# A change to a kernel

A Trainium2 kernel in raw Bass. Each change is traced through the code before it is run; then its result is given, and at the end why.

## The inputs

From the reference program:

~~~python
D_MODEL = 1024
BATCH = 1
SEQ = 256
DEPTH = 2
DEC_BATCH = 8
DEC_SEQ = 1
PAST_LEN = 2048
PAGE_SIZE = 128
HEAD_DIM = 64
MIX_WIDTH = D_MODEL
X_HEADS = 4
X_WIDTH = X_HEADS * HEAD_DIM
TOK_WIDTH = MIX_WIDTH - X_WIDTH
N_MEM = 256
M_HEADS = 8
M_HEAD_DIM = TOK_WIDTH // M_HEADS
CONV_W = 4
MLSTM_CHUNK = 64
N_Q = TOK_WIDTH // HEAD_DIM
N_KV = 4
GROUP = N_Q // N_KV
KV_WIDTH = N_KV * HEAD_DIM
CMP_STRIDE = 16
CMP_LEN = 2 * CMP_STRIDE
SLC_BLOCK = 64
N_SEL = 16
WINDOW = 512
Q_BLOCK = 128
D_FF = 2816
N_EXPERTS = 8
TOP_K = 2
E_FF = 7 * D_MODEL // 4
N_A = (DEPTH + 1) // 2
N_B = DEPTH // 2
A_IN = 4 * TOK_WIDTH + 2 * M_HEADS + X_WIDTH
B_IN = TOK_WIDTH + 6 * KV_WIDTH + 3 * N_Q + X_WIDTH
RMS_EPS = 1e-6
NEG = -1e30
BIG = 1e9
kernel_name = 'hybrid_mlstm_nsa_memory_decoder_step'
~~~

The reference program's inputs, by name, type and shape:

~~~text
x_prompt: float32 [1, 256, 1024]
x_sample: float32 [8, 1, 1024]
cache_mem_k: float32 [2, 8, 256, 4, 64]
cache_mem_v: float32 [2, 8, 256, 4, 64]
state_mlstm_C: float32 [1, 8, 8, 96, 96]
state_mlstm_n: float32 [1, 8, 8, 96]
state_mlstm_m: float32 [1, 8, 8]
state_mlstm_conv: float32 [1, 8, 3, 1536]
cache_nsa: float32 [1, 160, 128, 4, 4, 64]
cache_nsa_win: float32 [1, 8, 512, 2, 4, 64]
page_table: int32 [8, 16]
mem_prompt: float32 [1, 256, 1024]
norm_mix: float32 [2, 1024]
norm_mem: float32 [2, 1024]
norm_ffn: float32 [2, 1024]
norm_final: float32 [1024]
w_mem_kv: float32 [2, 1024, 512]
w_in_a: float32 [1, 1024, 3344]
b_gate_a: float32 [1, 16]
conv_a: float32 [1, 4, 1536]
head_norm_a: float32 [1, 768]
w_in_b: float32 [1, 1024, 2596]
b_gate_b: float32 [1, 36]
w_cmp1: float32 [1, 2, 2048, 64]
w_cmp2: float32 [1, 2, 64, 64]
pe_cmp: float32 [1, 2, 32, 64]
w_out: float32 [2, 1024, 1024]
w_ffn_gu: float32 [1, 1024, 5632]
w_ffn_d: float32 [1, 2816, 1024]
w_router: float32 [1, 1024, 8]
w_moe_gu: float32 [1, 8, 1024, 3584]
w_moe_d: float32 [1, 8, 1792, 1024]
~~~

## The kernel

This version passes the check below. Parts that the changes do not touch are left out, as marked.

~~~python
from contextlib import ExitStack
import numpy as np
import concourse.bass as bass
from concourse import mybir
F32 = mybir.dt.float32
F32R = mybir.dt.float32r
I32 = mybir.dt.int32
ALU = mybir.AluOpType
ACT = mybir.ActivationFunctionType
AX = mybir.AxisListType
P = 128
D = 1024
KT = D // P
TP, TS = 256, 8
NT = TP + TS
HD = 64
MH, MD = 8, 96
TOK = MH * MD
NQ, NKV, GRP = 12, 4, 3
NMEM = 256
XH = 4
# ... lines 22 to 26 left out
CST = 16
NSEG = PAST // CST
NCMP = NSEG - 1
NBLK = PAST // 64
NSEL = 16
EPS = 1e-6
FAR = 1e30
SLOPES = [float(np.float32(2.0) ** np.float32(-8.0 * (h + 1) / NQ)) for h in range(NQ)]
RING = 3
# ... lines 36 to 44 stand in the diff
    "proj_ev": (("woa_ev", 8), ("bq_ev", 6), ("bkv_ev", 9), ("wob_ev", 8)),
    "turn_ev": (("set_ev", 17), ("cvo_ev", 4), ("kd_ev", 8), ("kn_ev", 2), ("om_ev", 6), ("ur_lo", 6)),
    "once_dve": tuple((n, 1) for n in (
        "pre0", "mt_s", "bd0", "qk_done", "n_s", "bd", "hsq", "ms_q0", "ms_d0", "ms_p0", "ms_pte0", "mixm0", "u_split0",
        "bg_ev", "ms_q1", "ms_d1", "ms_p1", "ms_pte1", "mixm1", "qr_ev", "pc_d0", "pc_w", "pc_oe", "q12", "pc_d",
# ... lines 50 to 56 left out
    "once_act": (("ms_e0", 1), ("gates", 3), ("ms_e1", 1), ("pc_e0", 1), ("pc_te", 1), ("pc_e", 1),
# ... lines 58 to 67 left out
GUC, GUJ, GUK = 448, 4, 2
# ... lines 69 to 121 left out
def _cmp_prompt_arrays():
# ... lines 123 to 125 left out
    bias = -np.where(d >= 0, d, FAR) * np.array(SLOPES)[:, None]
# ... lines 127 to 132 left out
def bc(ap, axis, n):
    v = ap.unsqueeze(axis)
    shape = list(v.shape)
    shape[axis] = n
    return v.broadcast_to(tuple(shape))
def chunk_list(I):
# ... lines 139 to 143 left out
    def std(name, read, w, c0, c1, kt=KT):
        add(name, read, (0, P, (kt, c1 - c0), kview(w, c0, c1)))
    wa, wb, wo, wm = I["w_in_a"][0], I["w_in_b"][0], I["w_out"], I["w_mem_kv"]
    std("mkv0", ("mkv_mm", 2), wm[0], 0, 512)
    std("gxa", ("g_mm", 3), wa, 3072, 3344)
    for c in range(8):
        read = (("qk_mm", 4 * c + 4), ("v_mm", 3 * (c - 4) + 3), ("o_mm", 4 * (c - 6) + 4))[(c >= 4) + (c >= 6)]
        std(("q", "k", "v", "o")[c // 2] + str(c % 2), read, wa, 384 * c, 384 * c + 384)
    for m in range(4):
        sl = slice(256 * m, 256 * m + 256)
# ... lines 154 to 156 left out
    for j in range(DFF // 256):
        gu = I["w_ffn_gu"][0]
        add(f"gu{j}", ("ff_mm", 2 * j + 2), (0, P, (KT, 256), kview(gu, 256 * j, 256 * j + 256)),
            (KT * 256, P, (KT, 256), kview(gu, DFF + 256 * j, DFF + 256 * j + 256)))
# ... lines 161 to 171 stand in the diff
class Ring:
    def __init__(self, ch):
        self.at, loads = {}, [0] * RING
        for n, (name, _, dmas) in enumerate(ch):
# ... lines 176 to 178 left out
def build(nc, I, O):
    ctx = ExitStack()
    with ctx:
# ... lines 182 to 189 left out
        def S(name):
            name = STAGE.get(name, (name,))[0]
            if name not in sems:
                sems[name] = ctx.enter_context(nc.semaphore(name))
            return sems[name]
        def done(name, n=1):
            sem, before = STAGE.get(name, (name, 0))
            return S(sem), before + n
        bank = [ctx.enter_context(nc.psum_tensor(f"bank{i}", [P, 512], F32)) for i in range(8)]
# ... lines 199 to 216 left out
        uT, uT_r = sb_split("uT", [P, KT, NT])
# ... lines 218 to 222 left out
        mkv = sb("mkv", [P, 2, 512])
        mkT = sb("mkT", [P, 2, NMEM])
        xq = sb("xq", [P, 2, NT])
        mixm = sb("mixm", [P, 2, NT])
        small = sb("small", [P, 512])
# ... lines 228 to 230 left out
        def area(*shape, base=arena):
            n = int(np.prod(shape[1:]))
            a = top[0]
            top[0] += n
            assert top[0] <= nfree, (top[0], nfree)
            v = base[0:shape[0], a:a + n]
            if len(shape) > 2:
                names = "abcd"[:len(shape) - 1]
                v = v.rearrange(f"p ({' '.join(names)}) -> p {' '.join(names)}",
                                **{x: s for x, s in zip(names[:-1], shape[1:-1])})
            return v
# ... lines 242 to 250 left out
        sq = area(P, KT, NT)
# ... lines 252 to 380 left out
        kvS = area(TS, 6, 256)
# ... lines 382 to 388 left out
        perow = area(32, P)
        w2 = area(HD, 2, HD)
        vcp = area(P, NKV, HD)
        kcp2 = area(P, NKV, 16)
        hconst = area(HD, 2)
        pec = area(P, 2, CST)
# ... lines 395 to 397 left out
        qT = area(P, 6, NT)
        w1 = area(P, 2, 8, 2, HD)
        b_work = place()
        mem_u_b = area(P, KT, NMEM)
        top[0] = b_work
        pm_b = area(P, 2, NMEM)
        pmT_b = area(P, 2, 2, P)
# ... lines 405 to 413 stand in the diff
        sc = area(P, 3, 2, TP)
        pT = area(P, 2, 4, P)
        cmpt = area(P, 2, 2, NQ, 16)
        assert place() <= slc0 + CST * 512
        top[0] = slc0 + CST * 512
        x_place = place()
        xts = (ring[:, 1, SLOT // 2:SLOT], uT.rearrange("p k n -> p (k n)")[:, 0:SLOT // 2], area(P, SLOT // 2))
        xt0 = xts[2][:, 0:1024].rearrange("p (k n) -> p k n", k=2)
        hb = area(HD, 2, 512)
        hs = area(P, 2, 512)
        hs, kc = hs[0:HD], hs[HD:P]
# ... lines 425 to 450 left out
        kvP = area(P, 2, 6, 256)
# ... lines 452 to 491 left out
            def link(ins, name=None, signal=True):
                if not signal:
                    return
                s = name or own
                counts[s] = counts.get(s, 0) + 1
                ins.then_inc(S(s), 1)
                eng.wait_ge(*done(s, counts[s]))
# ... lines 499 to 507 left out
        MEMPLACES = [(pm_a, pmT_a, mks_a, mvs_a, mksT_a, xqz_a, pms_a, pmsT_a),
# ... lines 509 to 516 left out
        def gate_up(mm, signal, j, low):
            c0 = (j % 2) * P
# ... lines 519 to 537 left out
        def mem_turn(pe, tr, L):
            pe.wait_ge(S("mkv_ev"), 3 * L + 2)
            for j in range(2):
                for i in range(2):
                    m = tr(bank[5][:, NMEM * j + P * i:NMEM * j + P * i + P], mkv[:, i, P * j:P * j + P], P)
            m.then_inc(S(f"mkT_mm{L}"), 1)
# ... lines 544 to 548 left out
                link(V.tensor_copy(mkv[:, i, :], bank[5 + i][:, :]), "mkv_ev")
        def mem_turn_dve(dve, link, V, L):
            dve.wait_ge(*done(f"mkT_mm{L}"))
            link(V.tensor_copy(mkT.rearrange("p j n -> p (j n)"), bank[5][:, :]), "mkv_ev")
        def mem_store(pool, store, L):
            pool.wait_ge(S("mkv_ev"), 3 * L + 2)
# ... lines 555 to 558 left out
        def mem_load(pool, load, L):
# ... lines 560 to 562 left out
            mks, mvs = MEMPLACES[L][2:4]
            load("ld_mks", mks, I["cache_mem_k"][L].rearrange("b (p r) h d -> p b r (h d)", r=2))
            load("ld_mvs", mvs, I["cache_mem_v"][L].rearrange("b (p r) h d -> p b r (h d)", r=2))
        def mem_attend(pe, mm, tr, L, between=None):
            pm, pmT, mks, mvs, mksT, xqz, pms, pmsT = MEMPLACES[L]
            o = 8 * L
            def scores(n):
                h, i = n // 2, n % 2
                r = slice(64 * (h % 2), 64 * (h % 2) + 64)
                if n >= 2:
                    pe.wait_ge(S("ma_e"), o + n - 1)
                mm(bank[n % 2][:, 0:NMEM], xq[r, h // 2, P * i:P * i + P], mkT[r, h // 2, :]).then_inc(S("ma_s"), 1)
            def turn(n):
                pe.wait_ge(S("ma_p"), o + n + 1)
                if n >= 2:
                    pe.wait_ge(S("ma_pt"), o + n - 1)
                for t in range(2):
                    m = tr(bank[2 + n % 2][:, P * t:P * t + P], pm[:, n % 2, P * t:P * t + P], P)
                m.then_inc(S("ma_t"), 1)
            def values(n):
                h = n // 2
                pe.wait_ge(S("ma_pt"), o + n + 1)
                if n >= 2:
                    pe.wait_ge(S("ma_oe"), o + n - 1)
                for t in range(2):
                    m = mm(bank[4 + n % 2][:, 0:P], mkv[:, t, 256 + P * (h // 2):256 + P * (h // 2) + P],
                           pmT[:, n % 2, t, :], t == 0, t == 1)
                m.then_inc(S("ma_o"), 1)
# ... lines 591 to 599 left out
            pe.wait_ge(S("ld_mks"), 16 * L + 16)
            pe.wait_ge(*done(f"ms_q{L}"))
            pe.wait_ge(S("ma_oe"), o + 8)
            def turn_keys(b):
                if b >= 2:
                    pe.wait_ge(S("ms_k"), o + b - 1)
                for j in range(2):
                    for r in range(2):
                        m = tr(bank[b % 2][:, 256 * j + P * r:256 * j + P * r + P], mks[:, b, r, P * j:P * j + P], P)
                m.then_inc(S("ms_t"), 1)
            turn_keys(0)
            for b in range(TS):
                if b + 1 < TS:
                    turn_keys(b + 1)
                pe.wait_ge(S("ms_k"), o + b + 1)
# ... lines 615 to 617 left out
                m.then_inc(S("ms_s"), 1)
# ... lines 619 to 621 left out
            pe.wait_ge(S("ms_k"), o + 8)
# ... lines 623 to 626 left out
            pe.wait_ge(S("ld_mvs"), 16 * L + 16)
# ... lines 628 to 634 left out
        def mem_attend_dve(dve, link, V, L):
            pm, pmT, mks, mvs, mksT, xqz, pms, pmsT = MEMPLACES[L]
            o = 8 * L
            st = small[:, 0:64]
# ... lines 639 to 642 left out
            def maximum(n):
                dve.wait_ge(S("ma_s"), o + n + 1)
                link(V.tensor_reduce(st[:, 4 * (n % 2):4 * (n % 2) + 1], bank[n % 2][:, 0:NMEM], AX.X, ALU.max, negate=True), "ma_mx")
            def out(n):
                h, i = n // 2, n % 2
                r = slice(64 * (h % 2), 64 * (h % 2) + 64)
                dve.wait_ge(S("ma_o"), o + n + 1)
                link(V.tensor_copy(mixm[r, h // 2, P * i:P * i + P], bank[4 + n % 2][r, 0:P]), "ma_oe")
            maximum(0)
            maximum(1)
            for n in range(8):
                dve.wait_ge(S("ma_e"), o + n + 1)
                link(V.reciprocal(st[:, 4 * (n % 2) + 2:4 * (n % 2) + 3], st[:, 4 * (n % 2) + 1:4 * (n % 2) + 2]))
                link(V.tensor_scalar(pm[:, n % 2, :], pm[:, n % 2, :], st[:, 4 * (n % 2) + 2:4 * (n % 2) + 3], None, ALU.mult), "ma_p")
                dve.wait_ge(S("ma_t"), o + n + 1)
                link(V.tensor_copy(pmT[:, n % 2, :, :].rearrange("p t n -> p (t n)"), bank[2 + n % 2][:, 0:256]), "ma_pt")
# ... lines 659 to 663 left out
            for i in range(4):
                dve.wait_ge(S("ms_s"), o + 2 * i + 2)
                link(V.tensor_copy(pms[:, 2 * i:2 * i + 2, :].rearrange("p b n -> p (b n)"), bank[4 + i][0:XH, :]))
            mx, sm = small[0:XH, 64:72], small[0:XH, 72:80]
# ... lines 668 to 676 left out
            ov = bank[1][:, 0:32].rearrange("p (b c) -> p b c", b=TS)
            for h in range(XH):
                r = slice(64 * (h % 2), 64 * (h % 2) + 64)
                link(V.tensor_copy(mixm[r, h // 2, TP:NT], ov[r, :, 2 * (h // 2) + h % 2]), f"mixm{L}" if h == XH - 1 else None)
        def mem_attend_act(act, link, f, L):
            pm, pmT, mks, mvs, mksT, xqz, pms, pmsT = MEMPLACES[L]
            o = 8 * L
            st = small[:, 0:64]
            for n in range(8):
                act.wait_ge(S("ma_mx"), o + n + 1)
                if n >= 2:
                    act.wait_ge(S("ma_t"), o + n - 1)
                link(f(pm[:, n % 2, :], bank[n % 2][:, 0:NMEM], ACT.Exp, bias=st[:, 4 * (n % 2):4 * (n % 2) + 1],
                       accum_out=st[:, 4 * (n % 2) + 1:4 * (n % 2) + 2]), "ma_e")
            for b in range(TS):
                act.wait_ge(S("ms_t"), o + b + 1)
                if b >= 2:
                    act.wait_ge(S("ms_s"), o + b - 1)
# ... lines 695 to 700 stand in the diff
            mem_project(mm, w, 1, 0)
# ... lines 702 to 729 stand in the diff
            for k in range(KT):
                mm(bank[2][0:TS, 64:100], uT[:, k, TP:NT], w[:, k, 0:36], k == 0, k == KT - 1)
            for c in range(3):
# ... lines 733 to 744 stand in the diff
                    pe.wait_ge(*done("kd_ev", n - 1))
# ... lines 746 to 762 stand in the diff
            compress_prompt_pe(pe, mm, tr)
            pe.wait_ge(*done("qr_ev"))
            compress_keys(pe, mm, 0)
            compress_values(pe, mm, 0)
            pe.wait_ge(*done("kd_ev", 8))
            pe.wait_ge(S("kve"), 1)
            for i in range(2):
                for h in range(NQ):
                    r, a = slice(64 * (h % 2), 64 * (h % 2) + 64), 16 * (NQ * i + h)
                    m = mm(bank[5 + h % 2][:, a:a + 15], qT[r, h // 2, P * i:P * i + P], kcp2[r, h // GRP, 0:15])
# ... lines 773 to 778 left out
            for r in range(GRP):
                for a in range(8):
                    m = mm(bank[5 + r][:, HD * a:HD * a + HD], pcT3[32 * r:32 * r + 15, a, :], vcp[32 * r:32 * r + 15, a % 4, :])
            m.then_inc(S("pc_o"), 1)
            pe.wait_ge(*done("pc_oe"))
            def scores(n):
                h, i = n // 2, n % 2
                g, nk, r = h // GRP, P * (i + 1), slice(64 * (h % 2), 64 * (h % 2) + 64)
                q = qT[r, h // 2, P * i:P * i + P]
                if n:
                    pe.wait_ge(S("ps"), n)
                if n >= 2:
                    pe.wait_ge(S("p_oe"), n - 1)
                mm(bank[5][:, 0:nk], q, kdup[r, 0, g, 0:nk])
                mm(bank[5][:, TP:TP + nk], q, kdup[r, 1, g, 0:nk]).then_inc(S("p_s"), 1)
# ... lines 794 to 802 left out
            def values(n):
                h, i = n // 2, n % 2
                g = h // GRP
                pe.wait_ge(S("p_te"), n + 1)
                if n + 1 < 2 * NQ:
                    pe.wait_ge(S("ps"), n + 2)
                for br in range(2):
                    for t in range(i + 1):
                        m = mm(bank[5][:, HD * br:HD * br + HD], pT[:, n % 2, 2 * br + t, :],
                               kvP[:, t, 3 + 2 * br, HD * g:HD * g + HD], t == 0, t == i)
                m.then_inc(S("p_o"), 1)
# ... lines 814 to 824 left out
            for j in range(6):
# ... lines 826 to 829 left out
                m.then_inc(S("om_mm"), 1)
# ... lines 831 to 840 left out
            m.then_inc(S("pct"), 1)
# ... lines 842 to 847 left out
            def turn(n):
                b, c, j, keys = key_rows(n)
                if n % 10 == 0:
                    pe.wait_ge(S(f"ld_g{b % 3}"), 256 * (b // 3 + 1))
                if n % 10 == 8:
                    pe.wait_ge(S(f"ld_win{b % 2}"), 16 * (b // 2 + 1))
                if n >= 2:
                    pe.wait_ge(S("kt_e"), n - 1)
                for r in range(4):
                    m = tr(bank[n % 2][:, P * r:P * r + P], keys[:, r, :], P)
                m.then_inc(S("kt_t"), 1)
            def scores_s(b):
# ... lines 860 to 931 left out
            for m_ in range(KT):
# ... lines 933 to 936 left out
                c0 = (m_ % 2) * P
# ... lines 938 to 940 left out
                m.then_inc(S("wob_mm"), 1)
# ... lines 942 to 949 left out
            for n in range(6):
# ... lines 951 to 954 left out
                m.then_inc(S("ur_mm"), 1)
# ... lines 956 to 1040 left out
            for i in range(3):
# ... lines 1042 to 1044 left out
                m.then_inc(S("xr_mm"), 1)
# ... lines 1046 to 1055 left out
        def piece(t, o, r):
            q, j = t // 2 % 2, t % 2
            src = bank[t % 2][HD * o:HD * o + HD, :].rearrange("p (n i r) -> p r i n", i=8, r=2)[:, r, :, :]
            dst = flat(t)[HD * r:HD * r + HD, :].rearrange("p (i g n) -> p i g n", i=8, g=NKV)
            return dst[:, :, 2 * j + o, 32 * q:32 * q + 32], src
        def piece0(n, o, r):
            kd, j = n // 2, n % 2
            src = bank[n % 2][HD * o:HD * o + HD, 0:TP].rearrange("p (n i r) -> p r i n", i=8, r=2)[:, r, :, :]
            dst = xt0[HD * r:HD * r + HD, kd, :].rearrange("p (i g n) -> p i g n", i=8, g=NKV)
# ... lines 1065 to 1082 left out
        def compress_pe(pe, mm, tr, beside):
            def turn(t):
                c, h, kd = phase(t)
                q, j = t // 2 % 2, t % 2
                if t % 8 == 0:
                    pe.wait_ge(S(f"ld_c{h}"), 128 * c)
                for part in range(2):
                    pe.wait_ge(S(f"xe{part}"), 4 + t - 1)
                for n in range(4):
                    a = 256 * kd + P * j
                    m = tr(bank[t % 2][:, P * n:P * n + P], gat[:, h, 4 * q + n, a:a + P], P)
                m.then_inc(S("ct"), 1)
# ... lines 1095 to 1122 left out
        def compress_keys(pe, mm, c):
# ... lines 1124 to 1129 left out
            mm(bank[7][0:HD, 0:NKV * nv], w2[:, 0, :], hs[:, 0, 0:NKV * nv]).then_inc(S("kv2"), 1)
# ... lines 1131 to 1219 left out
        def compress_act(act, link, f, beside):
            for t in range(STEPS):
# ... lines 1222 to 1224 left out
                for r in range(2):
                    link(f(*piece(t, 0, r), ACT.Copy), "xe0", r == 1)
# ... lines 1227 to 1231 left out
                beside(t)
            compress_second(act, link, f, TS, 0)
            compress_second(act, link, f, TS, 1)
        def compress_gelu(act, link, f, c):
            nv = (TP // CST if c == 0 else NSEG) - 1
            for kd in range(2):
                act.wait_ge(S("hs"), 2 * c + kd + 1)
                o = hs[:, kd, 0:NKV * nv]
                link(f(o, o, ACT.Gelu_apprx_tanh, bias=hconst[:, kd:kd + 1]), "ge" if kd else None)
        def layer_b_dve(dve, link, V, norm):
            dve.wait_ge(S("ma_o"), 8)
# ... lines 1243 to 1276 stand in the diff
            q4 = qrow.rearrange("p (g r d) -> p g r d", g=NKV, r=GRP)
            for br in range(2):
                link(V.tensor_tensor(qprod.rearrange("p (g r d) -> p g r d", g=NKV, r=GRP), q4,
                                     bc(kvS[:, 2 + 2 * br, :].rearrange("p (g d) -> p g d", g=NKV), 2, GRP), ALU.mult))
                link(V.tensor_reduce(new_s[:, br, :], qprod.rearrange("p (h d) -> p h d", h=NQ), AX.X, ALU.add, negate=True))
# ... lines 1282 to 1291 left out
            bias, seen = cmpt[:, 0, :, :, 0:15], cmpt[:, 1, :, :, 0:15]
            mp, lp = (small[:, a:a + 24].rearrange("p (i h) -> p i h", i=2) for a in (192, 216))
            for o in range(2):
                src = bank[5 + o][:, 0:384].rearrange("p (i h n) -> p i h n", i=2, h=NQ)
# ... lines 1296 to 1310 left out
            def spread_queries(h):
                g = h // GRP
                src = qT[64 * (h % 2):64 * (h % 2) + 64, h // 2, TP:NT]
                link(V.tensor_copy(q12[:, :, g, h], src))
                link(V.tensor_copy(qblk[64 * (g % 2):64 * (g % 2) + 64, :, g // 2, h], src), "q12" if h == NQ - 1 else None)
# ... lines 1316 to 1324 left out
            def weigh(n):
                h, i = n // 2, n % 2
                s2 = small[:, 128 + 8 * (n % 4) + 2:128 + 8 * (n % 4) + 4]
                dve.wait_ge(S("p_e"), n + 1)
                link(V.reciprocal(s2, s2))
                link(V.tensor_tensor(s2, s2, gp[:, i, NQ + h:36:NQ], ALU.mult))
            def out(n):
                h, i = n // 2, n % 2
                b0 = 128 + 8 * (n % 4)
                o = oP[:, i, HD * h:HD * h + HD]
                dve.wait_ge(S("p_o"), n + 1)
                for br in range(2):
                    link(V.scalar_tensor_tensor(o, bank[5][:, HD * br:HD * br + HD], small[:, b0 + 2 + br:b0 + 3 + br], o,
                                                ALU.mult, ALU.add), "p_oe" if br else None)
# ... lines 1339 to 1351 left out
            for j in range(6):
                dve.wait_ge(*done("om_mm", j + 1))
# ... lines 1354 to 1356 left out
            mx, p_ = small[0:NQ, 160:168], pc[:, :, 0:NCMP]
# ... lines 1358 to 1372 left out
            dve.wait_ge(*done("pct"))
# ... lines 1374 to 1440 left out
            def low_part(c, e):
# ... lines 1442 to 1446 left out
                V.tensor_tensor(unit_low(c), unit_slot(c), unit_high(c), ALU.subtract).then_inc(S("m_sp"), 1)
            for m_ in range(KT):
                dve.wait_ge(*done("wob_mm", m_ + 1))
# ... lines 1450 to 1510 left out
            def low_hidden(e, g):
                first, n = TURNS[g]
                dve.wait_ge(S("m_th"), e * GUJ + (g + 1))
                V.tensor_tensor(hT_e[:, 1, first:first + n, :].rearrange("p k n -> p (k n)"), bank[6 + g % 2][:, 0:P * n],
                                hT_e[:, 0, first:first + n, :].rearrange("p k n -> p (k n)"), ALU.subtract).then_inc(S("m_tl"), 1)
# ... lines 1516 to 1543 left out
            def weigh_y(i):
                rows = P if i < 2 else TS
                dve.wait_ge(*done("xr_mm", i + 1))
# ... lines 1547 to 1552 left out
            def scale_y(i):
# ... lines 1554 to 1557 left out
                link(V.reciprocal(r, r), f"f_rc{i}")
# ... lines 1559 to 1567 left out
            scale_y(2)
        def layer_b_act(act, link, f, root):
            root(3, NT)
            act.wait_ge(*done("bg_ev"))
# ... lines 1572 to 1578 stand in the diff
            link(f(scp[:, :, :, 0:15], scp[:, :, :, 0:15], ACT.Exp), "pc_e0")
            act.wait_ge(*done("pc_t"))
            for i in range(2):
                link(f(pcT3[:, 4 * i:4 * i + 4, :].rearrange("p a q -> p (a q)"), bank[6 + i][0:96, :], ACT.Copy),
                     "pc_te" if i else None)
            def expo(n):
# ... lines 1585 to 1587 left out
                for br in range(2):
                    s_ = sc[:, n % 3, br, 0:nk]
                    link(f(s_, s_, ACT.Exp, bias=small[:, b0 + br:b0 + 1 + br], accum_out=small[:, b0 + 2 + br:b0 + 3 + br]),
                         "p_e" if br else None)
            def turned(n):
                nk = P * (n % 2 + 1)
                act.wait_ge(S("p_t"), n + 1)
                if n >= 2:
                    act.wait_ge(S("p_o"), n - 1)
                link(f(pT[:, n % 2, :, :].rearrange("p (a t) n -> p a (t n)", a=2)[:, :, 0:nk],
                       bank[6][:, :].rearrange("p (a k) -> p a k", a=2)[:, :, 0:nk], ACT.Copy), "p_te")
# ... lines 1599 to 1621 left out
            def high_part(c, e):
# ... lines 1623 to 1625 left out
                f(unit_high(c), unit_slot(c), ACT.Copy).then_inc(S("m_hi"), 1)
# ... lines 1627 to 1631 left out
            for n in range(6):
                i, cols = n // 2, slice(512 * (n % 2), 512 * (n % 2) + 512)
                b_ = bank[(4, 5, 0, 1, 6, 7)[n]]
                act.wait_ge(*done("ur_mm", n + 1))
# ... lines 1636 to 1649 left out
            def high_hidden(e, g):
                first, n = TURNS[g]
                act.wait_ge(S("m_tr"), e * GUJ + (g + 1))
                f(hT_e[:, 0, first:first + n, :].rearrange("p k n -> p (k n)"), bank[6 + g % 2][:, 0:P * n], ACT.Copy).then_inc(S("m_th"), 1)
# ... lines 1654 to 1696 left out
        def layer_b_pool(pool, load, store):
# ... lines 1698 to 1711 left out
            pool.wait_ge(*done("bkv_ev", 9))
# ... lines 1713 to 1721 left out
            pool.wait_ge(*done("mixm1"))
# ... lines 1723 to 1736 left out
            def low_pooled(e):
                for c in POOLED:
                    pool.wait_ge(S("m_hi"), e * UNITS + c + 1)
                    nc.gpsimd.tensor_tensor(unit_low(c), unit_slot(c), unit_high(c), ALU.subtract).then_inc(S("m_sq"), 1)
# ... lines 1741 to 1770 left out
        def moe_load(sp):
            def load(c, e):
                s = c % USLOTS
                if c < 4 * GUJ:
                    half, u, part = c // 8, c // 4 % 2, c % 4
                    a = EFF * u + 2 * GUC * half
                    src = I["w_moe_gu"][0, e].rearrange("(k p) c -> p k c", p=P)[:, GUK * part:GUK * part + GUK, a:a + 2 * GUC]
                else:
                    first, n = DOWN0[c - 4 * GUJ], DOWNK[c - 4 * GUJ]
                    src = I["w_moe_d"][0, e].rearrange("(k p) c -> p k c", p=P)[:, first:first + n, :]
                sp.dma_start(unit_slot(c), src).then_inc(S(f"mw{s}"), 16)
# ... lines 1782 to 1817 left out
        def _(sp):
# ... lines 1819 to 1827 left out
            def load(n):
# ... lines 1829 to 1833 left out
                for off, parts, dims, src in dmas:
                    k = int(np.prod(dims))
                    sp.dma_start(ring[0:parts, s, off:off + k].rearrange("p (k c) -> p k c", k=dims[0]), src)\
                      .then_inc(S(f"w_in{s}"), 16)
            first_late = len(chunks) - 3
            assert first_late % RING == 2
# ... lines 1840 to 1846 stand in the diff
                    if b:
                        sp.wait_ge(S("ct"), 4 + 16 * (b - 1) + 8 * half + 8)
                    for l in range(8):
                        sp.dma_start(gat[:, half, l, :], page_rows(numbers[8 * half + l], 0)).then_inc(S(f"ld_c{half}"), 16)
# ... lines 1851 to 1879 left out
        def _(pe):
            def got(name):
                s, loaded = ring_at.at[name]
                pe.wait_ge(S(f"w_in{s}"), loaded)
                return slot_view(name)
            def mm(out, lhsT, rhs, first=True, last=True, **kw_):
                return nc.tensor.matmul(out, lhsT, rhs, start=first, stop=last, **kw_)
            def tr(out, in_, n):
                return nc.tensor.transpose(out, in_, ident[0:n, 0:n])
# ... lines 1889 to 1923 left out
            pe.wait_ge(S("mkv_ev"), 3)
# ... lines 1925 to 1935 left out
            for t in range(16):
# ... lines 1937 to 1940 left out
                c0 = (t % 4) * MD
# ... lines 1942 to 1955 left out
            for t in range(MH):
# ... lines 1957 to 1962 left out
                c0 = (t % 4) * MD
# ... lines 1964 to 1990 left out
            def scores(h):
                q, k_ = qk[:, h, :], qk[:, MH + h, :]
                if h >= 2:
                    pe.wait_ge(S("hp"), h - 1)
                mm(s_bank[h % 2][:, 0:TP], k_[:, 0:P], q[:, 0:TP])
                mm(s_bank[h % 2][:, TP:384], k_[:, P:TP], q[:, P:TP])
                mm(m_bank[h % 2][:, 0:TP], sel8[0:MH, h, :], ab[:, 5, :])
                mm(m_bank[h % 2][0:MD, TP:2 * TP], sel8[0:MH, h, 0:MD], ab[:, 6, :]).then_inc(S("sc_mm"), 1)
                if h:
                    pe.wait_ge(S("kw_ev"), h)
                tr(bank[5][:, 0:MD], k_[:, 0:P], MD)
                tr(bank[5][:, MD:2 * MD], k_[:, P:TP], MD).then_inc(S("kt_mm"), 1)
# ... lines 2003 to 2055 left out
            def out_first():
                pe.wait_ge(S("ma_pt"), 8)
# ... lines 2058 to 2090 left out
        def _(dve):
# ... lines 2092 to 2192 left out
            def weigh(h):
                dve.wait_ge(S("wd_x"), h + 1)
                if h >= 2:
                    dve.wait_ge(S("nd_mm"), h - 1)
                s_ = sw[:, h % 2, :]
                link(V.tensor_tensor(s_, wdec[:, h % 2, :], s_bank[h % 2][:, 0:384], ALU.mult))
                link(V.tensor_tensor(s_[:, 0:P], s_[:, 0:P], tri, ALU.mult), signal=False)
                link(V.tensor_tensor(s_[:, TP:384], s_[:, TP:384], tri, ALU.mult), "sw")
                dve.wait_ge(S("kt_mm"), h + 1)
                if h >= 2:
                    dve.wait_ge(S("c_mm"), h - 1)
                link(V.tensor_scalar(kw[:, h % 2, 0, :], bank[5][:, 0:MD], bT[:, 0, MH + h:MH + h + 1], None, ALU.mult), signal=False)
                link(V.tensor_scalar(kw[:, h % 2, 1, :], bank[5][:, MD:2 * MD], bT[:, 1, MH + h:MH + h + 1], None, ALU.mult), "kw_ev")
# ... lines 2206 to 2280 left out
            def piece(n):
# ... lines 2282 to 2284 left out
                if n < DFF // P:
                    c0 = (n % 2) * P
# ... lines 2287 to 2308 left out
        def _(act):
            link = chain(act, "act")
            def f(out, in_, fn, **kw_):
                return nc.scalar.activation(out, in_, fn, **kw_)
# ... lines 2313 to 2341 left out
            for n in range(6):
                act.wait_ge(*done("v_mm", n + 1))
                c, i = n // 3, n % 3
                dst = vp[:, i, 384 * c:384 * c + 384] if i < 2 else vs[:, 384 * c:384 * c + 384]
# ... lines 2346 to 2369 left out
        def _(pool):
            def load(name, dst, src, **kw_):
                pool.dma_start(dst, src, **kw_).then_inc(S(name), 16)
            stores, named = [0], {}
            def store(dst, src, name="stored"):
                pool.dma_start(dst, src).then_inc(S(name), 16)
# ... lines 2376 to 2423 left out
def kernel(**inputs):
# ... lines 2425 to 2427 left out
    arrays, I, O = {}, {}, {}
# ... lines 2429 to 2431 left out
    for name, a in laid.items():
        a = np.ascontiguousarray(a)
        arrays[f"in_{name}"] = a
        I[name] = nc.dram_tensor(f"in_{name}", a.shape, mybir.dt.from_np(a.dtype), kind="ExternalInput").ap()
# ... lines 2436 to 2440 left out
~~~

## The check

Each version is built for the chip and then run in the instruction-level simulator with its race detector on. The run must end, and the outputs must be finite and agree with the reference within bounds. A version can fail by a data race, a semaphore race, a deadlock, NaN or inf, wrong values, a read of memory that it has not written, or a refusal by the build. The simulator fills memory that was never written with NaN and refuses most reads of bytes that still belong to an earlier tile. The race detector takes semaphore waits and drains, with what follows from them, as order. Queue order serves between TensorE's matmuls and transposes, except in the row-tile case below; on another engine it does not order a compute instruction's write after an earlier compute instruction's read, whatever the distance. It also counts as data races, when nothing orders them, two engines on one PSUM bank and 32-partition quadrant, reads included; two matmuls from different row tiles of one tiling mode into one bank and quadrant; and two Pool instructions in which different Q7 cores both read or both write the same 16 partitions, the cores being counted from each operand's start partition. A wait on an engine's compute instruction covers its earlier compute instructions. Most reads of SBUF or PSUM bytes last written under another tensor's name are refused, padding included.

## Change 1, to the kernel above

~~~diff
--- before.py
+++ after.py
@@ -36,9 +36,9 @@
 SLOT = 4096
 SHARED = {
     "proj_mm": (("g_mm", 3), ("qk_mm", 16), ("v_mm", 6), ("o_mm", 8), ("woa_mm", 8),
-                ("bq_mm", 6), ("bkv_mm", 9), ("bg_mm", 3), ("wob_mm", 8)),
+                ("bg_mm", 3), ("bq_mm", 6), ("bkv_mm", 9), ("wob_mm", 8)),
     "turn_mm": (("set_mm", 17), ("cvh_mm", 1), ("cvo_mm", 4), ("bT_mm", 1), ("qks_mm", 1), ("ms_pt0", 1),
-                ("kd_mm", 8), ("kn_mm", 2), ("ms_pt1", 1), ("om_mm", 6), ("pct", 1), ("ur_mm", 6), ("xr_mm", 3)),
+                ("ms_pt1", 1), ("kd_mm", 8), ("kn_mm", 2), ("om_mm", 6), ("pct", 1), ("ur_mm", 6), ("xr_mm", 3)),
     "once_mm": (("mkT_mm0", 1), ("gb_mm", 1), ("hn_mm", 1), ("hn_bc", 8), ("ms_o0", 1), ("mkT_mm1", 1), ("ms_o1", 1), ("qr_mm", 1),
                 ("pc_s0", 1), ("pc_t", 1), ("pc_o", 1), ("im", 1), ("oc_mm", 1), ("cm_t", 1), ("cm_b", 1), ("cm_o", 1),
                 ("rt", 1), ("cum", 1)),
@@ -161,11 +161,11 @@
     for m in range(KT):
         std(f"dn{m}", ("ff_mm", DFF // P + m + 1), I["w_ffn_d"][0], P * m, P * m + P, kt=DFF // P)
     std("mkv1", ("mkv_mm", 4), wm[1], 0, 512)
+    std("gxb", ("bg_mm", 3), wb, 2304, 2596)
     for c in range(2):
         std(f"bq{c}", ("bq_mm", 3 * c + 3), wb, 384 * c, 384 * c + 384)
     for c in range(3):
         std(f"bkv{c}", ("bkv_mm", 3 * c + 3), wb, 768 + 512 * c, 1280 + 512 * c)
-    std("gxb", ("bg_mm", 3), wb, 2304, 2596)
     for m in range(4):
         std(f"wob{m}", ("wob_mm", 2 * m + 2), wo[1], 256 * m, 256 * m + 256)
     return ch
@@ -405,9 +405,9 @@
         mks_b = area(P, TS, 2, 256)
         mvs_b = area(P, TS, 2, 256)
         mksT_b = area(P, 2, 512)
-        xqz_b = area(P, TS, 2, XH)
-        pms_b = sq.rearrange("p k n -> p (k n)")[0:XH, 0:TS * NMEM].rearrange("p (b n) -> p b n", b=TS)
-        pmsT_b = area(P, TS, 2, XH)
+        xqz_b = area(P, TS, 2, 32)
+        pms_b = sq.rearrange("p k n -> p (k n)")[:, 0:2 * NMEM].rearrange("p (a n) -> p a n", a=2)
+        pmsT_b = sq.rearrange("p k n -> p (k n)")[:, 512:1024].rearrange("p (a r m) -> p a r m", a=2, r=2)
         mem_end = place()
         top[0] = b_work
         gat = ring[:, 0:RING:2, :].rearrange("p s (l d) -> p s l d", l=8)
@@ -695,6 +695,156 @@
                 link(f(mksT[:, b % 2, :], bank[b % 2][:, :], ACT.Copy), "ms_k")
             act.wait_ge(*done(f"ms_d{L}"))
             link(f(pms, pms, ACT.Exp), f"ms_e{L}")
+        def memory_pe(pe, mm, tr):
+            pm, pmT, mks, mvs, mksT, xqz, pms, pmsT = MEMPLACES[1]
+            o = 8
+            def scores(n):
+                h, i = n // 2, n % 2
+                r = slice(64 * (h % 2), 64 * (h % 2) + 64)
+                if n == 0:
+                    pe.wait_ge(S("mkv_ev"), 6)
+                if n >= 2:
+                    pe.wait_ge(S("ma_e"), o + n - 1)
+                mm(bank[3][:, NMEM * i:NMEM * i + NMEM], xq[r, h // 2, P * i:P * i + P], mkT[r, h // 2, :]).then_inc(S("ma_s"), 1)
+            def turn(n):
+                pe.wait_ge(S("ma_p"), o + n + 1)
+                if n >= 2:
+                    pe.wait_ge(S("ma_pt"), o + n - 1)
+                for t in range(2):
+                    a = NMEM * (n % 2) + P * t
+                    m = tr(bank[4][:, a:a + P], pm[:, n % 2, P * t:P * t + P], P)
+                m.then_inc(S("ma_t"), 1)
+            def values(n):
+                h = n // 2
+                pe.wait_ge(S("ma_pt"), o + n + 1)
+                if n >= 2:
+                    pe.wait_ge(S("ma_oe"), o + n - 1)
+                for t in range(2):
+                    m = mm(bank[5][:, P * (n % 2):P * (n % 2) + P], mkv[:, t, 256 + P * (h // 2):256 + P * (h // 2) + P],
+                           pmT[:, n % 2, t, :], t == 0, t == 1)
+                m.then_inc(S("ma_o"), 1)
+            def turn_keys(b):
+                if b == 0:
+                    pe.wait_ge(S("ld_mks"), 32)
+                if b >= 2:
+                    pe.wait_ge(S("ms_k"), o + b - 1)
+                for j in range(2):
+                    for r in range(2):
+                        m = tr(bank[6 + b % 2][:, 256 * j + P * r:256 * j + P * r + P], mks[:, b, r, P * j:P * j + P], P)
+                m.then_inc(S("ms_t"), 1)
+            def scores_s(b):
+                if b == 0:
+                    pe.wait_ge(*done("ms_q1"))
+                pe.wait_ge(S("ms_k"), o + b + 1)
+                for j in range(2):
+                    m = mm(bank[2][32 * (b // 2):32 * (b // 2) + 32, NMEM * (b % 2):NMEM * (b % 2) + NMEM], xqz[:, b, j, :],
+                           mksT[:, b % 2, 256 * j:256 * j + 256], j == 0, j == 1)
+                m.then_inc(S("ms_s"), 1)
+            def slot(t):
+                if 0 <= t - 2 < 8:
+                    turn(t - 2)
+                if t < 8:
+                    scores(t)
+                if 0 <= t - 3 < 8:
+                    values(t - 3)
+                if 0 <= t - 4 < TS:
+                    turn_keys(t - 4)
+                if 0 <= t - 5 < TS:
+                    scores_s(t - 5)
+                if t == 14:
+                    pe.wait_ge(*done("ms_p1"))
+                    for a in range(2):
+                        for r in range(2):
+                            m = tr(bank[3][:, P * (2 * a + r):P * (2 * a + r) + P], pms[:, a, P * r:P * r + P], P)
+                    m.then_inc(S("ms_pt1"), 1)
+            def values_s():
+                pe.wait_ge(S("ld_mvs"), 32)
+                pe.wait_ge(*done("ms_pte1"))
+                pe.wait_ge(S("ma_pt"), o + 8)
+                for b in range(TS):
+                    for j in range(2):
+                        for r in range(2):
+                            a = 32 * (b // 2) + 2 * j
+                            m = mm(bank[4][:, 4 * b + 2 * j:4 * b + 2 * j + 2], mvs[:, b, r, P * j:P * j + P],
+                                   pmsT[:, b % 2, r, a:a + 2], r == 0, r == 1)
+                m.then_inc(S("ms_o1"), 1)
+            return slot, values_s
+        def memory_dve(dve, link, V):
+            pm, pmT, mks, mvs, mksT, xqz, pms, pmsT = MEMPLACES[1]
+            o = 8
+            st = small[:, 0:64]
+            def spread_queries():
+                link(V.memset(xqz, 0.0))
+                for h in range(XH):
+                    r = slice(64 * (h % 2), 64 * (h % 2) + 64)
+                    link(V.tensor_copy(xqz[r, :, h // 2, h], xq[r, h // 2, TP:NT]), "ms_q1" if h == XH - 1 else None)
+            def maximum(n):
+                dve.wait_ge(S("ma_s"), o + n + 1)
+                link(V.tensor_reduce(st[:, 4 * (n % 2):4 * (n % 2) + 1], bank[3][:, NMEM * (n % 2):NMEM * (n % 2) + NMEM],
+                                     AX.X, ALU.max, negate=True), "ma_mx")
+            def weigh(n):
+                dve.wait_ge(S("ma_e"), o + n + 1)
+                link(V.reciprocal(st[:, 4 * (n % 2) + 2:4 * (n % 2) + 3], st[:, 4 * (n % 2) + 1:4 * (n % 2) + 2]))
+                link(V.tensor_scalar(pm[:, n % 2, :], pm[:, n % 2, :], st[:, 4 * (n % 2) + 2:4 * (n % 2) + 3], None, ALU.mult), "ma_p")
+            def turned(n):
+                dve.wait_ge(S("ma_t"), o + n + 1)
+                link(V.tensor_copy(pmT[:, n % 2, :, :].rearrange("p t n -> p (t n)"), bank[4][:, NMEM * (n % 2):NMEM * (n % 2) + NMEM]), "ma_pt")
+            def out(n):
+                h, i = n // 2, n % 2
+                r = slice(64 * (h % 2), 64 * (h % 2) + 64)
+                dve.wait_ge(S("ma_o"), o + n + 1)
+                link(V.tensor_copy(mixm[r, h // 2, P * i:P * i + P], bank[5][r, P * (n % 2):P * (n % 2) + P]), "ma_oe")
+            def slot(t):
+                mx, sm = small[:, 64:66], small[:, 66:68]
+                both = bank[2][:, :].rearrange("p (a n) -> p a n", a=2)
+                if 0 <= t - 1 < 8:
+                    weigh(t - 1)
+                if t < 8:
+                    maximum(t)
+                if 0 <= t - 2 < 8:
+                    turned(t - 2)
+                if 0 <= t - 3 < 8:
+                    out(t - 3)
+                if t == 12:
+                    dve.wait_ge(S("ms_s"), o + TS)
+                    link(V.tensor_reduce(mx, both, AX.X, ALU.max))
+                    link(V.tensor_tensor(pms, both, bc(mx, 2, NMEM), ALU.subtract), "ms_d1")
+                if t == 13:
+                    dve.wait_ge(*done("ms_e1"))
+                    link(V.tensor_reduce(sm, pms, AX.X, ALU.add))
+                    link(V.reciprocal(sm, sm))
+                    link(V.tensor_tensor(pms, pms, bc(sm, 2, NMEM), ALU.mult), "ms_p1")
+                if t == 14:
+                    dve.wait_ge(*done("ms_pt1"))
+                    link(V.tensor_copy(pmsT.rearrange("p a r m -> p (a r m)"), bank[3][:, :]), "ms_pte1")
+            def out_s():
+                dve.wait_ge(*done("ms_o1"))
+                ov = bank[4][:, 0:32].rearrange("p (b c) -> p b c", b=TS)
+                for h in range(XH):
+                    r = slice(64 * (h % 2), 64 * (h % 2) + 64)
+                    link(V.tensor_copy(mixm[r, h // 2, TP:NT], ov[r, :, 2 * (h // 2) + h % 2]), "mixm1" if h == XH - 1 else None)
+            return spread_queries, slot, out_s
+        def memory_act(act, link, f):
+            pm, pmT, mks, mvs, mksT, xqz, pms, pmsT = MEMPLACES[1]
+            o = 8
+            st = small[:, 0:64]
+            for t in range(15):
+                if t < 8:
+                    act.wait_ge(S("ma_mx"), o + t + 1)
+                    if t >= 2:
+                        act.wait_ge(S("ma_t"), o + t - 1)
+                    a = 4 * (t % 2)
+                    link(f(pm[:, t % 2, :], bank[3][:, NMEM * (t % 2):NMEM * (t % 2) + NMEM], ACT.Exp, bias=st[:, a:a + 1],
+                           accum_out=st[:, a + 1:a + 2]), "ma_e")
+                b = t - 4
+                if 0 <= b < TS:
+                    act.wait_ge(S("ms_t"), o + b + 1)
+                    if b >= 2:
+                        act.wait_ge(S("ms_s"), o + b - 1)
+                    link(f(mksT[:, b % 2, :], bank[6 + b % 2][:, :], ACT.Copy), "ms_k")
+                if t == 13:
+                    act.wait_ge(*done("ms_d1"))
+                    link(f(pms, pms, ACT.Exp), "ms_e1")
         def layer_b_pe(pe, mm, tr, got, norm):
             pe.wait_ge(S("mem_u"), 2)
             w = got("mkv1")
@@ -702,28 +852,7 @@
             norm(3, NT)
             mem_project(mm, w, 1, 1)
             pe.wait_ge(S("nrm_out"), 4)
-            for t in range(6):
-                if t % 3 == 0:
-                    w = got(f"bq{t // 3}")
-                if t >= 2:
-                    pe.wait_ge(*done("bq_ev", t - 1))
-                c0 = (t % 3) * P
-                for k in range(KT):
-                    m = mm(bank[t % 2][:, 0:NT], w[:, k, c0:c0 + P], uT[:, k, :], k == 0, k == KT - 1)
-                m.then_inc(S("bq_mm"), 1)
-            mem_turn(pe, tr, 1)
-            for n in range(9):
-                c, i = n // 3, n % 3
-                if i == 0:
-                    w = got(f"bkv{c}")
-                if n >= 3:
-                    pe.wait_ge(*done("bkv_ev", n - 2))
-                a, z = P * i, min(P * i + P, NT)
-                for k in range(KT):
-                    m = mm(bank[2 + i][0:z - a, :], uT[:, k, a:z], w[:, k, :], k == 0, k == KT - 1)
-                m.then_inc(S("bkv_mm"), 1)
             w = got("gxb")
-            pe.wait_ge(*done("bkv_ev", 9))
             for i in range(2):
                 for k in range(KT):
                     mm(bank[2 + i][:, 0:36], uT[:, k, P * i:P * i + P], w[:, k, 0:36], k == 0, k == KT - 1)
@@ -733,12 +862,30 @@
                 for k in range(KT):
                     m = mm(bank[4][0:NQ, TS * c:TS * c + TS], w[:, k, NQ * c:NQ * c + NQ], uT[:, k, TP:NT], k == 0, k == KT - 1)
             m.then_inc(S("bg_mm"), 1)
-            pe.wait_ge(S("mkv_ev"), 6)
+            pe.wait_ge(S("mkv_ev"), 5)
             for j in range(2):
                 for k in range(KT):
-                    m = mm(bank[5 + j][:, 0:NT], w[:, k, 36 + P * j:36 + P * j + P], uT[:, k, :], k == 0, k == KT - 1)
+                    m = mm(bank[6 + j][:, 0:NT], w[:, k, 36 + P * j:36 + P * j + P], uT[:, k, :], k == 0, k == KT - 1)
                 m.then_inc(S("bg_mm"), 1)
-            pe.wait_ge(*done("bq_ev", 6))
+            mem_turn(pe, tr, 1)
+            beside, values_b = memory_pe(pe, mm, tr)
+            for t in range(15):
+                if t in (0, 3):
+                    w = got(f"bq{t // 3}")
+                if t >= 6 and t % 3 == 0:
+                    w = got(f"bkv{t // 3 - 2}")
+                if t >= 2:
+                    pe.wait_ge(*(done("bq_ev", t - 1) if t < 8 else done("bkv_ev", t - 7)))
+                c0, i = (t % 3) * P, t % 3
+                a, z = P * i, min(P * i + P, NT)
+                for k in range(KT):
+                    if t < 6:
+                        m = mm(bank[t % 2][:, 0:NT], w[:, k, c0:c0 + P], uT[:, k, :], k == 0, k == KT - 1)
+                    else:
+                        m = mm(bank[t % 2][0:z - a, :], uT[:, k, a:z], w[:, k, :], k == 0, k == KT - 1)
+                m.then_inc(S("bq_mm" if t < 6 else "bkv_mm"), 1)
+                beside(t)
+            pe.wait_ge(*done("bkv_ev", 9))
             for n in range(8):
                 br, g = n // 4, n % 4
                 if n >= 2:
@@ -746,17 +893,16 @@
                 for t in range(2):
                     m = tr(bank[n % 2][0:HD, P * t:P * t + P], kvP[:, t, 2 + 2 * br, HD * g:HD * g + HD], P)
                 m.then_inc(S("kd_mm"), 1)
-            pe.wait_ge(*done("bg_ev"))
             pe.wait_ge(S("ld_w1"), 96)
-            tr(bank[3][:, 0:32], perow, 32).then_inc(S("kn_mm"), 1)
+            tr(bank[6][:, 0:32], perow, 32).then_inc(S("kn_mm"), 1)
+            values_b()
             pe.wait_ge(*done("kn_ev", 1))
             for c in range(2):
                 for i in range(CST):
-                    m = mm(bank[4][0:HD, c:c + 1], w1[:, c, i % 8, i // 8, :], pec[:, c, i:i + 1], i == 0, i == CST - 1)
+                    m = mm(bank[7][0:HD, c:c + 1], w1[:, c, i % 8, i // 8, :], pec[:, c, i:i + 1], i == 0, i == CST - 1)
             m.then_inc(S("kn_mm"), 1)
             pe.wait_ge(*done("kn_ev", 2))
-            mem_attend(pe, mm, tr, 1)
-            pe.wait_ge(*done("mixm1"))
+            pe.wait_ge(*done("kd_ev", 8))
             for t in range(6):
                 m = tr(bank[6 + t // 4][0:TS, P * (t % 4):P * (t % 4) + P], qT[:, t, TP:NT], P)
             m.then_inc(S("qr_mm"), 1)
@@ -1243,34 +1389,38 @@
             link(V.tensor_tensor(mem_u_b, memT[:, :, :], bc(gain[:, MEM1 * KT:MEM1 * KT + KT], 2, NMEM), ALU.mult), "mem_u")
             norm(3, xT[:, :, :], NT, uT[:, :, :], MIX1)
             mem_rows_dve(dve, link, V, 1)
-            for t in range(6):
-                dve.wait_ge(*done("bq_mm", t + 1))
-                link(V.tensor_scalar(qT[:, t, :], bank[t % 2][:, 0:NT], HD ** -0.5, None, ALU.mult), "bq_ev")
-            mem_turn_dve(dve, link, V, 1)
-            for n in range(9):
-                c, i = n // 3, n % 3
-                dve.wait_ge(*done("bkv_mm", n + 1))
-                dst = kvP[:, i, 2 * c:2 * c + 2, :] if i < 2 else kvS[:, 2 * c:2 * c + 2, :]
-                src = bank[2 + i][0:(P if i < 2 else TS), :].rearrange("p (a d) -> p a d", a=2)
-                link(V.tensor_copy(dst, src), "bkv_ev")
             dve.wait_ge(*done("bg_mm", 1))
             dve.wait_ge(S("ld_gbb"), 32)
             for i in range(2):
                 link(V.tensor_tensor(gp[:, i, :], bank[2 + i][:, 0:36], gbp, ALU.add))
             link(V.tensor_tensor(g8, bank[2][0:TS, 64:100], gbp[0:TS, :], ALU.add))
             link(V.tensor_tensor(g12, bank[4][0:NQ, 0:3 * TS].rearrange("p (c b) -> p c b", c=3), bc(gb12, 2, TS), ALU.add), "bg_ev")
-            dve.wait_ge(*done("bg_mm", 3))
-            link(V.tensor_scalar(xq[:, 0, :], bank[5][:, 0:NT], HD ** -0.5, None, ALU.mult))
-            link(V.tensor_scalar(xq[:, 1, :], bank[6][:, 0:NT], HD ** -0.5, None, ALU.mult))
+            for j in range(2):
+                dve.wait_ge(*done("bg_mm", j + 2))
+                link(V.tensor_scalar(xq[:, j, :], bank[6 + j][:, 0:NT], HD ** -0.5, None, ALU.mult))
+            mem_turn_dve(dve, link, V, 1)
+            spread_memory, beside, out_b = memory_dve(dve, link, V)
+            spread_memory()
+            for t in range(15):
+                if t < 6:
+                    dve.wait_ge(*done("bq_mm", t + 1))
+                    link(V.tensor_scalar(qT[:, t, :], bank[t % 2][:, 0:NT], HD ** -0.5, None, ALU.mult), "bq_ev")
+                else:
+                    c, i = t // 3 - 2, t % 3
+                    dve.wait_ge(*done("bkv_mm", t - 5))
+                    dst = kvP[:, i, 2 * c:2 * c + 2, :] if i < 2 else kvS[:, 2 * c:2 * c + 2, :]
+                    src = bank[t % 2][0:(P if i < 2 else TS), :].rearrange("p (a d) -> p a d", a=2)
+                    link(V.tensor_copy(dst, src), "bkv_ev")
+                beside(t)
             for n in range(8):
                 dve.wait_ge(*done("kd_mm", n + 1))
                 link(V.tensor_copy(kdup[0:HD, n // 4, n % 4, :], bank[n % 2][0:HD, 0:TP]), signal=False)
                 link(V.tensor_copy(kdup[HD:P, n // 4, n % 4, :], bank[n % 2][0:HD, 0:TP]), "kd_ev")
             dve.wait_ge(*done("kn_mm", 1))
-            link(V.tensor_copy(pec.rearrange("p a b -> p (a b)"), bank[3][:, 0:32]), "kn_ev")
+            link(V.tensor_copy(pec.rearrange("p a b -> p (a b)"), bank[6][:, 0:32]), "kn_ev")
+            out_b()
             dve.wait_ge(*done("kn_mm", 2))
-            link(V.tensor_copy(hconst, bank[4][0:HD, 0:2]), "kn_ev")
-            mem_attend_dve(dve, link, V, 1)
+            link(V.tensor_copy(hconst, bank[7][0:HD, 0:2]), "kn_ev")
             dve.wait_ge(*done("qr_mm"))
             link(V.tensor_copy(qrow[:, 0:512], bank[6][0:TS, :]))
             link(V.tensor_copy(qrow[:, 512:TOK], bank[7][0:TS, 0:TOK - 512]), "qr_ev")
@@ -1572,7 +1722,7 @@
             link(f(gp, gp, ACT.Sigmoid), "gates")
             link(f(g12, g12, ACT.Sigmoid), "gates")
             link(f(g8, g8, ACT.Sigmoid), "gates")
-            mem_attend_act(act, link, f, 1)
+            memory_act(act, link, f)
             compress_prompt_act(act, link, f)
             compress_gelu(act, link, f, 0)
             act.wait_ge(*done("pc_d0"))
@@ -1840,7 +1990,7 @@
             for n in range(first_late):
                 load(n)
             sp.wait_ge(S("ld_pt"), 16)
-            sp.wait_ge(*done("bg_mm", 3))
+            sp.wait_ge(*done("bkv_mm", 9))
             for b in range(TS):
                 numbers = page_numbers(b)
                 for half in range(2):
~~~

### Trace

1. The hunks, in order.
- `SHARED`: `bg_mm` moves before `bq_mm` in `proj_mm`, and `ms_pt1` moves before `kd_mm` in `turn_mm`.
- `chunk_list`: `gxb` now follows `mkv1`. The chunk count is unchanged.
- Layer-B memory places: `xqz_b` grows to 32 columns per (b, j). `pms_b` and `pmsT_b` become two [P, 512] pieces of `sq`.
- New `memory_pe`, `memory_dve` and `memory_act`: banks 2 to 7; semaphores `ma_*` and `ms_*`.
- `layer_b_pe`: the gates come first and `xq` uses banks 6 and 7. Fifteen projection slots use banks 0 and 1, each followed by `beside(t)`. `perow` goes to bank 6, the step values to bank 4, `hconst` to bank 7.
- `layer_b_dve` and `layer_b_act`: the same reordering.
- SP: the gather waits for `bkv_mm` 9 in place of `bg_mm` 3.

2. Shared counters. `done` adds the counts that stand before a name, so the listed order must be the issue order. The PE issues `bg_mm` (3), then `bq_mm` (6), then `bkv_mm` (9), then `wob_mm`, as the new list says. In `turn_mm`, `ms_pt1` is issued in slot 14, ahead of the eight `kd_mm` and two `kn_mm`, which also matches. `proj_ev` keeps `bq_ev` before `bkv_ev`, the order of the slots. These counters agree with the code.

3. Ring and gather. `gat = ring[:, 0:RING:2, ...]` uses slots 0 and 2. `first_late % RING == 2` still holds since the length is unchanged. The four `wob` chunks are last, so `first_late` is `wob1`, `wob0` sits in slot 1, `bkv2` in slot 0 and `bkv1` in slot 2. `bkv_mm` 9 covers the reads of both gather slots, and `gxb`, formerly last before `wob`, is read earlier on the PE. Closed by the new wait.

4. Step keys and values. `xqz` is zeroed over all 32 columns, then four columns are filled. `scores_s(b)` writes 32 partitions at `32 * (b // 2)` and 256 columns at `256 * (b % 2)`, so all 128 x 512 of bank 2 is written before the `both` read. Is the partial sum of an even b lost when the odd b starts in the same quadrant? The even group has ended by then, and the Trainium skill's PSUM page says that a first matmul clears bits and not data. `pmsT[:, b % 2, r, 32*(b//2)+2j ...]` picks heads 2j and 2j+1 of batch b. Indices agree.

5. Does the three-engine loop deadlock? In DVE slot t, `weigh(t-1)` needs `ma_e` of t-1, which ACT makes from `ma_mx` of t-1, issued in DVE slot t-1. ACT trip t needs `ma_t` o+t-1, which is `turn(t-2)`, issued in PE slot t before `scores(t)`. PE slot 5 `scores_s(0)` needs `ms_k` 9, from ACT trip 4, whose `ms_t` comes from PE slot 4. At the end: `scores_s(7)` in PE slot 12, `ms_d1` in DVE slot 12, `ms_e1` in ACT trip 13, `ms_p1` in DVE slot 13, turn in PE slot 14. Each need points backwards, so no cycle appears.

6. Bank 3, first trips. The lines are `mm(bank[3][:, NMEM * i:NMEM * i + NMEM], xq..., mkT...).then_inc(S("ma_s"), 1)` on the PE, `V.tensor_reduce(..., bank[3][:, NMEM * (n % 2):...])` on the DVE, and `f(pm[...], bank[3][:, NMEM * (t % 2):...], ACT.Exp ...)` on ACT. Both halves lie in one bank, on all four quadrants.
- PE slot 0: projection 0, then `scores(0)` after `mkv_ev` 6; `ma_s` becomes 9.
- PE slot 1: projection 1 into bank 1. `if t >= 2` fails, so there is no `bq_ev` wait; `got` is not called at t = 1. `turn(-1)` is skipped. `scores(1)` has neither the `n == 0` nor the `n >= 2` wait. It writes bank 3, columns 256 to 511.
- DVE slot 0: evacuates projection 0, then `maximum(0)` waits for `ma_s` 9 and reads bank 3, columns 0 to 255.
- ACT trip 0: waits for `ma_mx` 9, then reads the same columns.
Is there a path from `maximum(0)` or the exp of 0 to `scores(1)`? The PE passes no wait between `scores(0)` and `scores(1)`, so none exists. In the other direction, `maximum(0)` waits only for the increment of `scores(0)`, which does not cover `scores(1)`. The two are unordered in one bank and quadrant.

7. A middle trip, t = 5. PE projection 5 waits for `bq_ev` 4 (unit 3). `turn(3)` waits for `ma_p` o+4, that is `weigh(3)`, which stands in DVE slot 4 before `maximum(4)`. `scores(5)` waits for `ma_e` o+4, the exp of 3. From PE slot 4, `values(1)` waits only for `ma_pt` o+2. Nothing reaches `maximum(4)` or the exp of 4, both reading columns 0 to 255 of bank 3 while `scores(5)` writes columns 256 to 511. The missing order recurs and is no accident of the first trip. The older `mem_attend` wrote `bank[n % 2]`, so its two scores in flight were in separate banks.

8. Other shared banks. In bank 4, `turn(n)` waits for `ma_p` n+1 and for `ma_pt` n-1, that is `turned(n-2)`. `turned(n-1)` follows `maximum(n+1)` in DVE slot n+1, while `ma_p` of n comes before that maximum, so this copy too can meet the transpose. In bank 5, `values(n)` waits for `ma_oe` of n-2 and `ma_pt` of n; in slot n+2 `turned(n)` precedes `out(n-1)`, so `out(n-1)` is unordered with `values(n)`. Banks 6 and 7 alternate whole and keep their `ms_k` waits.

9. Tail. `perow` to bank 6 follows the copy of key 6, since `scores_s(6)` waited for its `ms_k`. Bank 7 likewise by `scores_s(7)`. `values_b` waits for `ma_pt` o+8 and for `ms_pte1` before bank 4. The query turn waits for `kn_ev` 2, after both copies out. These close.

10. Weighing. The counters, ring, indices and cycle check hold. The halves of banks 3, 4 and 5 are treated as separate memories, while the skill's PSUM page says that a different address in the same bank and quadrant still collides. The first case, `scores(1)` against `maximum(0)`, has no ordering wait on any schedule. The forecast is a PSUM bank conflict reported as a data race.

Verdict before the run: it fails with a data race (chance of passing: 6 in 100).

### Result

The version failed with a data race.

~~~text
PsumBankConflict: PSUM bank conflict (core 0): DVE READ(bank3) and the earlier PE WRITE(bank3) both use PSUM bank 3, partitions 0-31, and nothing orders them: the earlier instruction is PE instruction #2507 and engine DVE is only synchronized with PE instructions through #2498.
Prior Instruction I-6091 :  PE Matmult out=[dt.float32@bank3_set+256:[[512, 128], [1, 256]]] in=[dt.float32@mkT_set:[[512, 64], [1, 256]], dt.float32@xq_set+128:[[528, 64], [1, 128]]] start_tensor_calc=True stop_tensor_calc=True tile_size=(64, 128) tile_position=(0, 0)  update:S[ma_s]++1
Current Instruction I-11401 : DVE TensorReduce wait:S[ma_s]>=9 out=[dt.float32@small_set:[[512, 128], [1, 1]]] in=[dt.float32@bank3_set:[[512, 128], [1, 256]]] op=AluOpType.max axis=AxisListType.X negate=True  update:S[ma_mx]++1
~~~

## Trying a fix

Step 6 found it: PE #2507 (`I-6091`, `bank3_set+256`) is `scores(1)`, DVE `I-11401` is `maximum(0)`, synchronized through #2498, `scores(0)`. Steps 7 and 8 give the recurrence and banks 4 and 5. Each PE write must wait for the previous unit's last reader.

~~~diff
--- before.py
+++ after.py
@@ -704,11 +704,11 @@
                 if n == 0:
                     pe.wait_ge(S("mkv_ev"), 6)
-                if n >= 2:
-                    pe.wait_ge(S("ma_e"), o + n - 1)
+                if n:
+                    pe.wait_ge(S("ma_e"), o + n)
                 mm(bank[3][:, NMEM * i:NMEM * i + NMEM], xq[r, h // 2, P * i:P * i + P], mkT[r, h // 2, :]).then_inc(S("ma_s"), 1)
             def turn(n):
                 pe.wait_ge(S("ma_p"), o + n + 1)
-                if n >= 2:
-                    pe.wait_ge(S("ma_pt"), o + n - 1)
+                if n:
+                    pe.wait_ge(S("ma_pt"), o + n)
                 for t in range(2):
                     a = NMEM * (n % 2) + P * t
@@ -718,6 +718,6 @@
                 h = n // 2
                 pe.wait_ge(S("ma_pt"), o + n + 1)
-                if n >= 2:
-                    pe.wait_ge(S("ma_oe"), o + n - 1)
+                if n:
+                    pe.wait_ge(S("ma_oe"), o + n)
                 for t in range(2):
                     m = mm(bank[5][:, P * (n % 2):P * (n % 2) + P], mkv[:, t, 256 + P * (h // 2):256 + P * (h // 2) + P],
~~~

Bank 3 now runs score, maximum, exp in turn, which also separates `scores(1)` from `scores(2)`, on another row tile. Banks 4 and 5 wait for the preceding copy out. Each new wait in a PE slot needs only DVE or ACT work fed by earlier PE slots, so no cycle arises. No space or counter changes. The remaining risk is a fault hidden behind the first, likely in left-out load or placement lines. Chance of passing: 80 in 100.

The patched version passed the check.

The run confirms that the three waits remove the reported race and bring no deadlock; the patched version was not run on a chip. It cures the fault, since every new score, transpose or value write now follows the readers of the unit before it. What is given up is the overlap of one unit's write with the previous unit's reads in banks 3, 4 and 5. The bank 4 and bank 5 waits were not tested alone.

## Why change 1 failed

The rule that decides it is the check's: two engines on one PSUM bank and 32-partition quadrant need an order, so separate columns do not help. Before the change `mem_attend` kept neighbouring units in `bank[n % 2]`, `bank[2 + n % 2]` and `bank[4 + n % 2]`.

A chip can be harmed too. The PSUM page of the Trainium skill says that a TensorE write coinciding with a VectorE read in one bank and quadrant raises `PSUM_COLLISION`, and that the reader mostly gets wrong data.

The trace in hindsight. The forecast was right, by the real cause. Step 6 decided it, by the very pair and bank of the message.

Step 3 rested partly on left-out lines, the chunk-to-slot rule of `Ring`.

Step 8 named further faults in banks 4 and 5. The failing run stopped before showing them, but the code supports them: of the copies out of its own bank, `turn(n)` waited only for those up to `turned(n-2)`, and `values(n)` only for those up to `out(n-2)`. The patched version has neither, since `turn` waits for `ma_pt` at `o + n` and `values` for `ma_oe` at `o + n`.

The trace did not weigh row tiles: `scores(2)`, on another row tile than `scores(1)`, waited only for `ma_e` of unit 0, so no semaphore ordered the two in bank 3. The failing run did not show this, and the first new wait closes it.

The failing run did not settle steps 5 and 9. The patched version passed with the slot order and the tail unchanged, which bears out both.

To carry over. When a change folds a double buffer from two PSUM banks into two column halves of one bank, check that waits order each TensorE write against the previous unit's readers on other engines, one way or the other, because the checker and the PSUM page count by bank and 32-partition quadrant and not by column.
